# Two two-layer transformer blocks: mixed attention, MLP, gating, windowed attention, retention

A Trainium2 kernel in Tile, and a series of changes to it. Each change is traced through the code, then its result is given.

The kernel runs `block1` and then `block2`, two layers each, over 256 tokens held as two tiles of 128 partitions. `Weights.load` brings a weight slab into `raw` by DMA, then ScalarE copies it into a `hi` part and a subtract on VectorE or GpSimd leaves the remainder in `lo`. TensorE forms each product with these weights from three matmuls, hi by hi, lo by hi and hi by lo, accumulated in PSUM banks. Attention generators wait in `self.side`, and `tick` advances the first two of them between matmuls, while `self.late` holds closures that `flush` runs at set points. Tile orders the engines by the data dependences, by the slots of each tag and, for pinned instructions, by program order.

## The inputs

The reference program's inputs, by name, type and shape:

~~~text
x: float32 [1, 256, 1024]
p: float32 [2, 1, 256, 256]
positions: int32 [1, 256]
w_in: float32 [2, 1024, 3404]
b_forget: float32 [2, 4]
lambda_q1: float32 [2, 32]
lambda_k1: float32 [2, 32]
lambda_q2: float32 [2, 32]
lambda_k2: float32 [2, 32]
diff_subln: float32 [2, 64]
sinks: float32 [2, 4]
w_out: float32 [2, 1024, 1024]
norm_pre_mix: float32 [2, 1024]
norm_post_mix: float32 [2, 1024]
norm_pre_mlp: float32 [2, 1024]
norm_post_mlp: float32 [2, 1024]
w_mlp_up: float32 [2, 1024, 4096]
w_mlp_down: float32 [2, 4096, 1024]
w_ple_proj: float32 [2, 256, 1024]
w_ple_gate: float32 [2, 1024, 1024]
rel_bias_2: float32 [32, 18]
w_in_2: float32 [2, 1024, 11648]
b_in_2: float32 [2, 11648]
w_attn_proj_2: float32 [2, 384, 1024]
w_ret_proj_2: float32 [2, 2048, 1024]
w_out_2: float32 [2, 1024, 1024]
ln1_g_2: float32 [2, 1024]
ln1_b_2: float32 [2, 1024]
w_ffn_gate_2: float32 [2, 1024, 2816]
w_ffn_up_2: float32 [2, 1024, 2816]
w_ffn_down_2: float32 [2, 2816, 1024]
ln2_g_2: float32 [2, 1024]
ln2_b_2: float32 [2, 1024]
~~~

## The kernel

This version passes the check below. Parts that the changes do not touch are left out, as marked.

~~~python
import math
from contextlib import ExitStack
import numpy as np
import concourse.bass as bass
import concourse.tile as tile
from concourse import mybir
from concourse._compat import with_exitstack
F32 = mybir.dt.float32
F32R = mybir.dt.float32r
I32 = mybir.dt.int32
AF = mybir.ActivationFunctionType
ALU = mybir.AluOpType
AX = mybir.AxisListType
P = 128
D = 1024
S = 256
DEPTH = 2
NT = S // P
KT = D // P
D_IN = 3404
D_FF = 4096
D_PLE = 256
TOPK = 64
EPS = 1e-6
NEG = -1e30
GONE = -3e38
LAM_INIT = [0.8 - 0.6 * math.exp(-0.3 * i) for i in range(DEPTH)]
TWO_PI = 2.0 * math.pi
N_GROUPS = 3
GROUP_HEADS = 6
RET_HEADS = 4
D_FF_2 = 2816
ALPHA = (2 * DEPTH) ** 0.25
LN_EPS = 1e-5
GN_EPS = 1e-5
# ... lines 36 to 68 left out
class Weights:
    def __init__(self, tc, ctx, raw_bufs, part_bufs):
        self.nc = tc.nc
        self.raw = ctx.enter_context(tc.tile_pool(name="wraw", bufs=raw_bufs))
        self.hi = ctx.enter_context(tc.tile_pool(name="whi", bufs=part_bufs))
        self.lo = ctx.enter_context(tc.tile_pool(name="wlo", bufs=part_bufs))
        self.lo_engines = [tc.nc.vector]
        self.n = 0
    def load(self, w, kt0, nk, c0, nc_):
        nc = self.nc
        raw = self.raw.tile([P, 2048], F32, name="wraw", tag="wraw")
        rv = raw[:, : nk * nc_].rearrange("p (k c) -> p k c", k=nk)
        per = max(1, min(nk, 1024 // nc_))
        step = per if self.n < 4 else nk
        for k in range(0, nk, step):
            nc.sync.dma_start(rv[:, k:k + step], w[(kt0 + k) * P:(kt0 + min(k + step, nk)) * P, c0:c0 + nc_].rearrange(
                "(k p) c -> p k c", p=P))
        parts = []
        for k0 in range(0, nk, per):
            kn = min(per, nk - k0)
            hi = self.hi.tile([P, 1024], F32R, name="whi", tag="whi")
            lo = self.lo.tile([P, 1024], F32R, name="wlo", tag="wlo")
            n = kn * nc_
            src = raw[:, k0 * nc_:k0 * nc_ + n]
            nc.scalar.activation(hi[:, :n], src, AF.Copy)
            eng = self.lo_engines[self.n % len(self.lo_engines)]
            self.n += 1
            eng.tensor_tensor(lo[:, :n], src, hi[:, :n].bitcast(F32), op=ALU.subtract)
            parts.append((hi, lo))
        def get(kt):
            j, r = divmod(kt - kt0, per)
            hi, lo = parts[j]
            return hi[:, r * nc_:(r + 1) * nc_], lo[:, r * nc_:(r + 1) * nc_]
        return get
    def rows(self, w, k0, nk):
        gets = [self.load(w, k, min(2, k0 + nk - k), 0, 1024) for k in range(k0, k0 + nk, 2)]
        return lambda kt: gets[(kt - k0) // 2](kt)
    def cols(self, w, c0, n, nk=KT):
        per = min(nk, 2048 // n)
        gets = [self.load(w, k0, min(per, nk - k0), c0, n) for k0 in range(0, nk, per)]
        return lambda kt: gets[kt // per](kt)
class Net:
    def __init__(self, ctx, tc, a, out):
        self.tc, self.nc, self.a, self.out, self.ctx = tc, tc.nc, a, out, ctx
        pool = lambda name, bufs, **k: ctx.enter_context(tc.tile_pool(name=name, bufs=bufs, **k))
# ... lines 114 to 118 left out
        self.w = Weights(tc, ctx, 2, 6)
        self.side = []
        self.late = []
        self.ident = self.keep.tile([P, P], F32, name="ident")
        self.mhalf = self.keep.tile([P, 4], F32, name="mhalf")
        self.nc.gpsimd.memset(self.mhalf, -0.5)
        self.X = [self.keep.tile([P, D], F32, name=f"x{t}") for t in range(NT)]
    def push(self, gen):
        self.side.append(gen)
    def tick(self, n=1, active=2):
        for _ in range(n):
            for gen in self.side[:active]:
                if next(gen, self) is self:
                    self.side.remove(gen)
    def pin(self, ins):
        self.tc.keep_in_program_order(ins)
    def flush(self):
        while self.late:
            self.late.pop(0)()
    def until(self, *gens):
        while any(g in self.side for g in gens):
            self.tick()
    def drain(self):
        while self.side:
            self.tick()
    def bank(self, pool=None):
        return (pool or self.at).tile([P, 512], F32, name="bank", tag="bank")
    def load_const(self, key):
        src = self.a[key]
        t = self.const.tile(list(src.shape), F32, name="c_" + key, tag="c_" + key)
        self.nc.gpsimd.dma_start(t, src)
        return t
    def row(self, ap, eng=None):
        t = self.rows.tile([P, D], F32, name="row", tag="row")
        (eng or self.nc.gpsimd).dma_start(t, ap.partition_broadcast(P))
        return t
    def rsqrt(self, v, scale, eps):
        nc = self.nc
        n = v.shape[-1]
        y = self.small.tile([P, n], F32, name="ry", tag=f"ry{n}", bufs=6)
        nc.vector.tensor_scalar(y, v, scale, eps, op0=ALU.mult, op1=ALU.add)
        nc.gpsimd.tensor_tensor(y, y, self.mhalf[:, :n], op=ALU.pow)
        return y
    def split(self, src, hi, lo):
        self.nc.scalar.activation(hi, src, AF.Copy)
        self.nc.vector.tensor_tensor(lo, src, hi.bitcast(F32), op=ALU.subtract)
    def new_parts(self, nk, pool=None):
        pool = pool or self.parts
        return [tuple(pool.tile([P, 4, S], F32R, name=n, tag=n) for n in ("phi", "plo")) for _ in range(0, nk, 4)]
    @staticmethod
    def part(parts, kt):
        hi, lo = parts[kt // 4]
        return hi[:, kt % 4, :], lo[:, kt % 4, :]
    def transpose_in(self, src, parts, t, n, k0=0):
        nc = self.nc
        ps = self.bank()
        for j in range(n):
            nc.tensor.transpose(ps[:, j * P:(j + 1) * P], src[:, j * P:(j + 1) * P], self.ident)
        hi, lo = parts[k0 // 4]
        v = ps[:, :n * P].rearrange("p (k c) -> p k c", k=n)
        k0 %= 4
        self.split(v, hi[:, k0:k0 + n, t * P:(t + 1) * P], lo[:, k0:k0 + n, t * P:(t + 1) * P])
    def mm_tok(self, ps, parts, t, kts, get, start=True, stop=True, kbase=0):
        nc = self.nc
        sl = slice(t * P, (t + 1) * P)
        for n, kt in enumerate(kts):
            xh, xl = self.part(parts, kt)
            wh, wl = get(kt + kbase)
            first, last = start and n == 0, stop and n == len(kts) - 1
            nc.tensor.matmul(ps, xh[:, sl], wh, start=first, stop=False)
            nc.tensor.matmul(ps, xl[:, sl], wh, start=False, stop=False)
            nc.tensor.matmul(ps, xh[:, sl], wl, start=False, stop=last)
            if n % 4 == 3 or n == len(kts) - 1:
                self.tick()
    def mm_pair(self, pss, parts, t, kts, get, start=True, stop=True, kbase=0, apart=0):
        nc = self.nc
        sl = slice(t * P, (t + 1) * P)
        kts = list(kts)
        n0 = len(kts) - apart
        steps = [(kt, (0, 1)) for kt in kts[:n0]] + [(kt, (j,)) for j in range(2) for kt in kts[n0:]]
        for n, (kt, js) in enumerate(steps):
            xh, xl = self.part(parts, kt)
            wh, wl = get(kt + kbase)
            for x, w, m in ((xh, wh, 0), (xl, wh, 1), (xh, wl, 2)):
                for j in js:
                    nc.tensor.matmul(pss[j], x[:, sl], w[:, j * 512:(j + 1) * 512], start=start and kt == kts[0] and m == 0,
                                     stop=stop and kt == kts[-1] and m == 2)
            if n % 2:
                self.tick()
    def mm_rows(self, pss, parts, get, nk=KT, start=True):
        n = min(6, nk)
        segs = [(0, 0, n), (1, 0, nk - n), (0, n, nk), (1, nk - n, nk)]
        for t, a, b in segs:
            if b > a:
                self.mm_pair(pss[t], parts, t, range(a, b), get, start and a == 0, b == nk, apart=2 if b == nk else 0)
            self.flush()
    def mm_dim(self, ps, parts, kts, get, c, start=True, stop=True, kbase=0, **kw):
        nc = self.nc
        for n, kt in enumerate(kts):
            xh, xl = self.part(parts, kt)
            wh, wl = get(kt + kbase)
            wh, wl = wh[:, c:c + P], wl[:, c:c + P]
            first, last = start and n == 0, stop and n == len(kts) - 1
            nc.tensor.matmul(ps, wh, xh, start=first, stop=False, **kw)
            nc.tensor.matmul(ps, wh, xl, start=False, stop=False, **kw)
            nc.tensor.matmul(ps, wl, xh, start=False, stop=last, **kw)
        self.tick()
    def square_sum(self, srcs, pin=False):
        ss = self.small.tile([P, len(srcs)], F32, name="ss", tag="ss")
        for j, s in enumerate(srcs):
            scr = self.wk.tile([P, 512], F32, name="sq", tag="w2")
            ins = self.nc.scalar.activation(scr[:, :s.shape[-1]], s, AF.Square, accum_out=ss[:, j:j + 1])
            if pin:
                self.pin(ins)
        return ss
    def total(self, ss):
        o = self.small.tile([P, 1], F32, name="tot", tag="tot")
        self.nc.vector.tensor_tensor(o, ss[:, 0:1], ss[:, 1:2], op=ALU.add)
        return o
    def tr_heads(self, dst, src, t, nb):
        ps = self.bank()
        for j in range(nb):
            self.nc.tensor.transpose(ps[:, j * P:(j + 1) * P], src[:, j * P:(j + 1) * P], self.ident)
        self.nc.scalar.activation(dst[:, :, t * P:(t + 1) * P],
                                  ps[:, :nb * P].rearrange("p (k c) -> p k c", k=nb), AF.Copy)
    def soft(self, t, qs, ks, add, scale, nh, rows, sm, nm, sink=None):
        nc = self.nc
        nk = (t + 1) * P
        mx = self.small.tile([P, nh], F32, name="mx", tag="mx")
        pr = self.wk.tile([P, 4, S], F32, name="pr", tag="w4")
# ... lines 249 to 260 left out
        else:
            nc.vector.scalar_tensor_tensor(nm, mx, scale, sink, op0=ALU.mult, op1=ALU.max)
            es = self.small.tile([P, nh], F32, name="es", tag="es")
# ... lines 264 to 272 left out
    def pv(self, t, pr, v, nh, done):
        nc = self.nc
        pts = []
        for kb in range(t + 1):
# ... lines 277 to 279 left out
            pt = self.wk.tile([P, 4, P], F32, name="pt", tag="pt")
# ... lines 281 to 288 left out
    def setup1(self):
        nc = self.nc
        freq, pos_i = self.freq, self.pos_i
        pos = self.const.tile([P, NT], F32, name="pos")
        self.pin(nc.vector.tensor_copy(pos, pos_i))
        n = 48
        ang = self.wk.tile([P, 2, NT, n], F32, name="ang", tag="sc")
        for t in range(NT):
            nc.vector.tensor_scalar(ang[:, 0, t], freq, pos[:, t:t + 1], None, op0=ALU.mult)
        k = self.const.tile([P, NT, n], F32, name="turns")
        magic = 1.5 * 2.0 ** 23
        nc.vector.tensor_scalar(k, ang[:, 0], 1.0 / TWO_PI, magic, op0=ALU.mult, op1=ALU.add)
        nc.vector.tensor_scalar(k, k, magic, None, op0=ALU.subtract)
        c1 = 6.28125
        c2 = float(np.float32(np.round((TWO_PI - c1) * 2 ** 20) / 2 ** 20))
# ... lines 304 to 309 left out
        sc = self.wk.tile([P, 2, NT, n], F32, name="sincos", tag="sc")
        nc.scalar.activation(sc, ang, AF.Sin)
        self.cs, self.sn = {}, {}
        for d, o in ((64, 0), (32, 32)):
            h = d // 2
            cs = self.const.tile([P, NT, d], F32, name=f"cs{d}")
            sn = self.const.tile([P, NT, d], F32, name=f"sn{d}")
# ... lines 317 to 321 left out
    def setup1b(self):
        nc = self.nc
        lq = self.lq
        le = self.const.tile([P, DEPTH, 2], F32, name="le")
        scr = self.const.tile([P, 32], F32, name="lscr")
        for i in range(DEPTH):
            for j in range(2):
                self.pin(nc.vector.scalar_tensor_tensor(
                    scr, lq[:, i, 2 * j, :], 1.0, lq[:, i, 2 * j + 1, :], op0=ALU.mult, op1=ALU.mult,
                    accum_out=le[:, i, j:j + 1]))
        nc.scalar.activation(le, le, AF.Exp)
        self.neglam = self.const.tile([P, DEPTH], F32, name="neglam")
        nc.vector.tensor_tensor(self.neglam, le[:, :, 1], le[:, :, 0], op=ALU.subtract)
        for i in range(DEPTH):
            nc.vector.tensor_scalar(self.neglam[:, i:i + 1], self.neglam[:, i:i + 1], -LAM_INIT[i], None, op0=ALU.add)
        for i in range(DEPTH):
            self.pin(nc.vector.tensor_scalar(
                self.subln[:, i, :], self.subln[:, i, :], 1.0 - LAM_INIT[i], None, op0=ALU.mult))
    def rope(self, dst, ps, d, t):
        nc = self.nc
        n = ps.shape[-1]
        h, H = d // 2, n // d
        cs, sn = self.csr[d][t], self.snr[d][t]
        v = self.wk.tile([P, 512], F32, name="rope", tag="w2")
        p3 = ps.rearrange("p (h e) -> p h e", e=d)
        u3 = dst.rearrange("p (h e) -> p h e", e=d)
        v3 = v[:, :n].rearrange("p (h e) -> p h e", e=d)
        bc = lambda x: x[:, None, :].to_broadcast([P, H, x.shape[-1]])
        nc.vector.tensor_tensor(u3, p3, bc(cs), op=ALU.mult)
        nc.vector.tensor_tensor(v3[:, :, :h], p3[:, :, h:], bc(sn[:, :h]), op=ALU.mult)
        nc.vector.tensor_tensor(v3[:, :, h:], p3[:, :, :h], bc(sn[:, h:]), op=ALU.mult)
        nc.vector.tensor_tensor(dst, dst, v[:, :n], op=ALU.add)
    def finish(self, po, sm, dst):
        nc = self.nc
        rs = self.small.tile([P, 4], F32, name="rsum", tag="rsum")
        nc.vector.reciprocal(rs, sm)
        nc.vector.tensor_tensor(dst.rearrange("p (h e) -> p h e", h=4), po.rearrange("p (h e) -> p h e", h=4),
                                rs[:, :, None].to_broadcast([P, 4, 64]), op=ALU.mult)
    @staticmethod
    def head(x, j, rows=64):
        return x[(j * rows) % P:(j * rows) % P + rows, (j * rows) // P, :]
    def attend(self, t, qT, kT, v, vhead, add, dst, sink=None):
        sm = self.small.tile([P, 4], F32, name="sm", tag="sm")
        nm = self.small.tile([P, 4], F32, name="nm", tag="nm")
        pr = self.soft(t, lambda h: self.head(qT, h)[:, t * P:(t + 1) * P], lambda h: self.head(kT, h)[:, :(t + 1) * P],
                       add, 0.125, 4, lambda h: h % 2, sm, nm, sink)
        yield
        yield from self.pv(t, pr, lambda kb, h: v[kb][:, vhead(h) * 64:vhead(h) * 64 + 64], 4,
                           lambda po: self.finish(po, sm, dst))
    def index(self, t, iqT, ikT, iw, out):
        nc, wk = self.nc, self.wk
        nk = (t + 1) * P
        cm = self.causal[:, S - nk:]
        score = wk.tile([P, S], F32, name="score", tag="sc")
        prev = cm
        for u in range(4):
            hp0, j = 2 * (u // 2), u % 2
            ps = self.bank()
            for n in range(2):
                nc.tensor.matmul(ps[:, n * S:n * S + nk], iqT[64 * j:64 * j + 64, hp0 + n, t * P:(t + 1) * P],
                                 ikT[64 * j:64 * j + 64, 0, :nk], start=True, stop=True)
            rl = wk.tile([P, 2, S], F32, name="rl", tag="w2")
            nc.scalar.activation(rl[:, :, :nk], ps.rearrange("p (j s) -> p j s", j=2)[:, :, :nk], AF.Relu)
            for n in range(2):
                h = 2 * (hp0 + n) + j
                nc.vector.scalar_tensor_tensor(score[:, :nk], rl[:, n, :nk], iw[:, h:h + 1], prev[:, :nk],
                                               op0=ALU.mult, op1=ALU.add)
                prev = score
            yield
        mx = self.small.tile([P, 8], F32, name="top", tag="top")
        for r in range(TOPK // 8):
            nc.vector.max(mx, score[:, :nk])
            nc.vector.match_replace(score[:, :nk], mx, score[:, :nk], GONE)
            if r % 2 == 1:
                yield
        nc.vector.tensor_scalar(score[:, :nk], score[:, :nk], GONE, NEG, op0=ALU.not_equal, op1=ALU.mult)
        nc.vector.tensor_tensor(score[:, :nk], score[:, :nk], cm, op=ALU.min)
        out[t] = score
    def chain(self, *gens):
        for g in gens:
            yield from g
    def differ(self, i, t, qT, kT, v, mix):
        nc, wk = self.nc, self.wk
        nk = (t + 1) * P
        cm = self.causal[:, S - nk:]
        df = wk.tile([P, 4, nk], F32, name="df", tag=f"df{t}")
        for u in range(2):
            sub = lambda h: 2 * u + h % 2 + 4 * (h // 2)
            sm = self.small.tile([P, 4], F32, name="sm", tag="sm")
            nm = self.small.tile([P, 4], F32, name="nm", tag="nm")
            pr = self.soft(t, lambda h: self.head(qT, sub(h), 32)[:, t * P:(t + 1) * P],
                           lambda h: self.head(kT, sub(h), 32)[:, :nk], lambda h: cm, 32 ** -0.5, 4, lambda h: h % 2,
                           sm, nm)
            yield
            rs = self.small.tile([P, 4], F32, name="rsum", tag="rsum")
            nc.vector.reciprocal(rs, sm)
            nc.vector.tensor_scalar(rs[:, 1:4:2], rs[:, 1:4:2], self.neglam[:, i:i + 1], None, op0=ALU.mult)
            for h in range(2):
                nc.vector.tensor_scalar(pr[:, 2 * h, :nk], pr[:, 2 * h, :nk], rs[:, 2 * h:2 * h + 1], None,
                                        op0=ALU.mult)
                nc.vector.scalar_tensor_tensor(df[:, u + 2 * h, :], pr[:, 2 * h + 1, :nk], rs[:, 2 * h + 1:2 * h + 2],
                                               pr[:, 2 * h, :nk], op0=ALU.mult, op1=ALU.add)
        yield
        def norm(po):
            o = wk.tile([P, 4, 64], F32, name="oc", tag="sc")
            sq = wk.tile([P, 4, 64], F32, name="ocs", tag="sc")
            p4 = po.rearrange("p (h e) -> p h e", h=4)
            nc.scalar.activation(o, p4, AF.Copy)
            nc.scalar.activation(sq, p4, AF.Square)
            v4 = self.small.tile([P, 4], F32, name="v4", tag="v4")
            nc.vector.tensor_reduce(v4, sq, axis=AX.X, op=ALU.add)
            r4 = self.rsqrt(v4, 1.0 / 64, EPS)
            nc.vector.tensor_tensor(o, o, r4[:, :, None].to_broadcast([P, 4, 64]), op=ALU.mult)
            nc.vector.tensor_tensor(mix[:, 512:768].rearrange("p (h e) -> p h e", h=4), o,
                                    self.subln[:, i, None, :].to_broadcast([P, 4, 64]), op=ALU.mult)
        yield from self.pv(t, df, lambda kb, h: v[kb][:, h * 64:h * 64 + 64], 4, norm)
    def layer1(self, i, xT):
# ... lines 439 to 442 left out
        def scale(t):
            rstd[t] = self.rsqrt(self.total(self.ssq[t]), 1.0 / D, EPS)
            for d in (64, 32):
                for src, dst in ((self.cs, self.csr), (self.sn, self.snr)):
                    m = wk.tile([P, d], F32, name=f"cr{d}", tag=f"cr{d}")
                    nc.vector.tensor_scalar(m, src[d][:, t, :], rstd[t], None, op0=ALU.mult)
                    dst[d].append(m)
# ... lines 450 to 454 left out
        self.late.append(lambda: scale(1))
        def proj(c0, n):
            get = self.w.cols(w_in, c0, n)
            res = []
            for t in range(NT):
                ps = self.bank(self.acc)[:, :n]
                self.mm_tok(ps, xT, t, range(KT), get)
                res.append(ps)
                self.flush()
            return res
        def keep(tag, ps, n, t):
            o = wk.tile([P, 256], F32, name=tag, tag=tag)[:, :n]
            nc.scalar.activation(o, ps, AF.Copy, scale=rstd[t])
            return o
        def roped(tag, pss, n, d):
            res = []
            for t in range(NT):
                o = wk.tile([P, 512 if n == 512 else 256], F32, name=tag, tag=tag)[:, :n]
                self.rope(o, pss[t], d, t)
                res.append(o)
            return res
        def qT_kT(q, k):
            res = [wk.tile([P, 2, S], F32, name=n, tag=n) for n in ("qT", "kT")]
            for t in range(NT):
                for dst, src in zip(res, (q, k)):
                    self.tr_heads(dst, src[t], t, 2)
            return res
        mix = [wk.tile([P, D], F32, name="mix", tag="mix") for _ in range(NT)]
# ... lines 483 to 485 left out
        iqT = wk.tile([P, 4, S], F32, name="iqT", tag="w4")
# ... lines 487 to 490 left out
        ikT = wk.tile([P, 1, S], F32, name="ikT", tag="ikT")
        iw, bq = [], []
        for t in range(NT):
            ik2 = wk.tile([P, 2, 64], F32, name="ik2", tag="ik2")
            nc.vector.tensor_copy(ik2, ik[t][:, None, :].to_broadcast([P, 2, 64]))
            self.tr_heads(ikT, ik2.rearrange("p a b -> p (a b)"), t, 1)
            o = self.small.tile([P, 8], F32, name="iw", tag="iw")
            nc.vector.tensor_scalar(o, ps[t][:, 64:72], rstd[t], 8 ** -0.5 * 64 ** -0.5, op0=ALU.mult, op1=ALU.mult)
            iw.append(o)
            bq.append(keep("bq", ps[t][:, 72:328], 256, t))
        sel = [None] * NT
        for t in range(NT):
            self.push(self.index(t, iqT, ikT, iw[t], sel))
        if i == 0:
            self.setup1b()
        self.pin(nc.scalar.preload_act_table_set("natural_log_exp_and_others"))
        self.w.lo_engines = [nc.vector, nc.gpsimd]
        ps = proj(0, 512)
        q = roped("rq", [p[:, :256] for p in ps], 256, 64)
        k = roped("rk", [p[:, 256:] for p in ps], 256, 64)
        qTa, kTa = qT_kT(q, k)
        ps = proj(512, 256)
        va = each(lambda t: keep("v", ps[t], 256, t))
        def att_a(t):
            yield from self.attend(t, qTa, kTa, va, lambda h: h, lambda h: sel[t][:, :(t + 1) * P], mix[t][:, 0:256])
# ... lines 516 to 519 left out
        for t in range(NT):
            z = self.small.tile([P, 4], F32, name="bz", tag="bz")
            e = self.small.tile([P, 4], F32, name="be", tag="be")
            o = self.small.tile([P, 4], F32, name="nlf", tag="nlf")
            nc.vector.scalar_tensor_tensor(z, ps[t][:, :4], rstd[t], self.bfor[:, i, :], op0=ALU.mult, op1=ALU.add)
            nc.vector.scalar_tensor_tensor(e, z, -1.0, z, op0=ALU.mult, op1=ALU.min)
            nc.scalar.activation(e, e, AF.Exp)
            nc.scalar.activation(e, e, AF.Ln, bias=1.0)
            nc.vector.tensor_scalar(z, z, 0.0, None, op0=ALU.min)
            nc.vector.tensor_tensor(o, e, z, op=ALU.subtract)
            nlf.append(o)
        cq = roped("rq", [p[:, 4:260] for p in ps], 256, 32)
        ps = proj(1608, 512)
        bk = each(lambda t: keep("bk", ps[t][:, :256], 256, t))
        vb = each(lambda t: keep("v", ps[t][:, 256:], 256, t))
        qTb, kTb = qT_kT(bq, bk)
        def att_b():
            pc = self.bank()
            nc.tensor.matmul(pc[:, 0:4], self.upper[:, :P], nlf[0], start=True, stop=True)
            nc.tensor.matmul(pc[:, 4:8], self.upper[:, P:], nlf[0], start=True, stop=False)
            nc.tensor.matmul(pc[:, 4:8], self.upper[:, :P], nlf[1], start=False, stop=True)
            ncum = self.small.tile([P, 2, 4], F32, name="ncum", tag="ncum")
            nc.vector.tensor_copy(ncum, pc[:, :8].rearrange("p (t h) -> p t h", t=2))
            dec = [wk.tile([P, 4, (t + 1) * P], F32, name="dec", tag=f"df{t}") for t in range(NT)]
# ... lines 544 to 558 left out
            for t in range(NT):
                yield from self.attend(t, qTb, kTb, vb, lambda h: h, lambda h: dec[t][:, h, :], mix[t][:, 256:512])
        gen_b = att_b()
        self.push(gen_b)
        ps = proj(2380, 512)
        ck = roped("rk", [p[:, :256] for p in ps], 256, 32)
        vc = each(lambda t: keep("v", ps[t][:, 256:], 256, t))
        qTc, kTc = qT_kT(cq, ck)
        for t in range(NT):
            self.push(self.differ(i, t, qTc, kTc, vc, mix[t]))
        ps = proj(2892, 512)
        dq = roped("rq", [p[:, :256] for p in ps], 256, 64)
        dk = roped("rk", [p[:, 256:384] for p in ps], 128, 64)
        vd = each(lambda t: keep("v", ps[t][:, 384:], 128, t))
        dk2 = []
        for t in range(NT):
            o = wk.tile([P, 2, 2, 64], F32, name="dk2", tag="rk")
            nc.vector.tensor_copy(o, dk[t].rearrange("p (g e) -> p g e", g=2)[:, :, None, :].to_broadcast([P, 2, 2, 64]))
            dk2.append(o.rearrange("p g a e -> p (g a e)"))
        qTd, kTd = qT_kT(dq, dk2)
        def att_d(t):
            yield from self.attend(t, qTd, kTd, vd, lambda h: h // 2, lambda h: self.window[:, S - (t + 1) * P:],
                                   mix[t][:, 768:1024], self.sink[:, i, :])
        for t in range(NT):
            self.push(att_d(t))
        gpost = self.row(a["norm_post_mix"][i])
        gmlp = self.row(a["norm_pre_mlp"][i])
        gboth = self.row(a["norm_post_mix"][i])
        nc.gpsimd.tensor_tensor(gboth, gboth, gmlp, op=ALU.mult)
        self.until(gen_a, gen_b)
        get = self.w.rows(a["w_out"][i], 0, KT)
        pss = [[self.bank(self.acc) for _ in range(2)] for _ in range(NT)]
        mT = self.new_parts(KT)
        for t in range(NT):
            self.transpose_in(mix[t][:, :512], mT, t, 4)
        for t in range(NT):
            self.mm_pair(pss[t], mT, t, range(4), get, stop=False)
        self.drain()
        xg = []
        self.transpose_in(mix[0][:, 512:], mT, 0, 4, 4)
        self.mm_pair(pss[0], mT, 0, range(4, 6), get, start=False, stop=False)
        self.transpose_in(mix[1][:, 512:], mT, 1, 4, 4)
        self.mm_pair(pss[0], mT, 0, range(6, 8), get, start=False, apart=2)
        self.mm_pair(pss[1], mT, 1, range(4, 8), get, start=False, apart=2)
        for t in range(NT):
            o = wk.tile([P, D], F32, name="xg", tag="mix")
            nc.gpsimd.tensor_tensor(o, X[t], gmlp, op=ALU.mult)
            xg.append(o)
        hT = self.new_parts(KT)
        def norm(t):
            ss = self.square_sum(pss[t])
            u = wk.tile([P, D], F32, name="u", tag="w4")
            for j in range(2):
                sl = slice(j * 512, (j + 1) * 512)
                nc.vector.tensor_tensor(u[:, sl], pss[t][j], gboth[:, sl], op=ALU.mult)
            r = self.rsqrt(self.total(ss), 1.0 / D, EPS)
            for j in range(2):
                sl = slice(j * 512, (j + 1) * 512)
                nc.vector.scalar_tensor_tensor(xg[t][:, sl], u[:, sl], r, xg[t][:, sl], op0=ALU.mult, op1=ALU.add)
                self.transpose_in(xg[t][:, sl], hT, t, 4, 4 * j)
            for j in range(2):
                sl = slice(j * 512, (j + 1) * 512)
                self.pin(nc.scalar.activation(u[:, sl], pss[t][j], AF.Copy, scale=r))
            us[t] = u
        def update(t):
            self.pin(nc.gpsimd.tensor_tensor(us[t], us[t], gpost, op=ALU.mult))
            nc.gpsimd.tensor_tensor(X[t], X[t], us[t], op=ALU.add)
        us = [None] * NT
        norm(0)
        self.late += [lambda: norm(1), lambda: update(0), lambda: update(1)]
        NG = D_FF // 512
        def up(f):
            get = self.w.cols(a["w_mlp_up"][i], f * 512, 512)
            rT = self.new_parts(4)
            if f == 0:
                for t in range(NT):
                    ps = self.bank()
                    self.mm_tok(ps, hT, t, range(KT), get)
                    self.flush()
                    r = wk.tile([P, 512], F32, name="rlu", tag="w2")
                    self.pin(nc.scalar.activation(r, ps, AF.Relu))
                    self.pin(nc.vector.tensor_tensor(r, ps, r, op=ALU.mult))
                    self.transpose_in(r, rT, t, 4)
                return rT
            hi, lo = rT[0]
            for c in (0, 2):
                ps = self.bank()
                for e in range(2):
                    self.mm_dim(ps[:, e * S:(e + 1) * S], hT, range(KT), get, (c + e) * P)
                r = wk.tile([P, 2, S], F32, name="rlu", tag="w2")
                rf = r.rearrange("p e c -> p (e c)")
                nc.scalar.activation(rf, ps, AF.Relu)
                nc.vector.tensor_tensor(rf, ps, rf, op=ALU.mult)
                self.split(r, hi[:, c:c + 2, :], lo[:, c:c + 2, :])
            return rT
        if i == 0:
            self.push(self.setup2())
# ... lines 656 to 658 left out
        for f in range(NG - 2):
            cur = up(f + 1)
            get = self.w.rows(a["w_mlp_down"][i], f * 4, 4)
            for t in range(NT):
                self.mm_pair(accs[t], prev, t, range(4), get, start=f == 0, stop=False, kbase=f * 4)
            prev = cur
            if f == 0:
                self.w.lo_engines = [nc.vector]
            if f == 2:
                ssq = [self.square_sum([X[t][:, :512], X[t][:, 512:]], True) for t in range(NT)]
        cur = up(NG - 1)
        get = self.w.rows(a["w_mlp_down"][i], 4 * NG - 8, 8)
        self.mm_rows(accs, prev + cur, lambda kt: get(4 * NG - 8 + kt), 8, start=False)
        pin = wk.tile([P, NT, D_PLE], F32, name="pin", tag="w2")
        nc.gpsimd.dma_start(pin, a["p"][i, 0].rearrange("(t p) d -> p t d", p=P))
        pT = self.new_parts(2)
        for t in range(NT):
            self.transpose_in(pin[:, t, :], pT, t, 2)
        xT = self.new_parts(KT)
        def norm_mlp(t):
            rr = self.small.tile([P, 2], F32, name="rr", tag="rr")
# ... lines 680 to 683 left out
            u = wk.tile([P, D], F32, name="u", tag="w4")
# ... lines 685 to 695 left out
        pp = [wk.tile([P, D], F32, name="pp", tag="mix") for _ in range(NT)]
# ... lines 697 to 710 left out
        def gated(t):
            for j in range(2):
                sl = slice(j * 512, (j + 1) * 512)
                s = wk.tile([P, 512], F32, name="sg", tag="w2")
# ... lines 715 to 722 left out
            if not last:
                self.ssq[t] = self.square_sum([X[t][:, :512], X[t][:, 512:]])
        gated(0)
        self.late.append(lambda: gated(1))
        return nT
    def begin(self):
        nc = self.nc
        g = self.rows.tile([P, D], F32, name="row", tag="row")
        half = [slice(0, 512), slice(512, 1024)]
        nc.gpsimd.dma_start(self.ident, self.a["ident"])
        self.pos_i = self.const.tile([P, NT], I32, name="pos_i")
        nc.gpsimd.dma_start(self.pos_i, self.a["positions"].rearrange("o (t p) -> p (o t)", p=P))
        self.freq = self.load_const("freq")
        def load(t):
            for sl in half:
                nc.sync.dma_start(self.X[t][:, sl], self.a["x"][0, t * P:(t + 1) * P, sl])
        load(0)
        for sl in half:
            nc.scalar.dma_start(g[:, sl], self.a["norm_pre_mix"][0, sl].partition_broadcast(P))
        self.lq = self.wk.tile([P, DEPTH, 4, 32], F32, name="lq", tag="sc")
        for j, nm in enumerate(("lambda_q1", "lambda_k1", "lambda_q2", "lambda_k2")):
            nc.gpsimd.dma_start(self.lq[:, :, j, :], self.a[nm].partition_broadcast(P))
        self.subln = self.const.tile([P, DEPTH, 64], F32, name="subln")
        nc.gpsimd.dma_start(self.subln, self.a["diff_subln"].partition_broadcast(P))
        self.causal = self.load_const("causal")
        self.bfor = self.const.tile([P, DEPTH, 4], F32, name="bfor")
        nc.gpsimd.dma_start(self.bfor, self.a["b_forget"].partition_broadcast(P))
        self.sink = self.const.tile([P, DEPTH, 4], F32, name="sink")
        nc.gpsimd.dma_start(self.sink, self.a["sinks"].partition_broadcast(P))
# ... lines 752 to 755 left out
        def take(t):
            for j, sl in enumerate(half):
                s = self.wk.tile([P, 512], F32, name="xg", tag="w2")
                nc.vector.tensor_tensor(s, self.X[t][:, sl], g[:, sl], op=ALU.mult)
                self.transpose_in(s, xT, t, 4, 4 * j)
            self.ssq[t] = self.square_sum([self.X[t][:, sl] for sl in half])
# ... lines 762 to 764 left out
    def block1(self, depth=DEPTH):
        b = dict(w2=5, w4=3, sc=4, rq=4, rk=4, bq=2, bk=2, v=6, cr64=4, cr32=4, qT=2, kT=2, mix=2, ikT=1, ik2=1, pt=2,
                 df0=1, df1=1)
        with self.tc.tile_pool(name="const1", bufs=1) as self.const, Tags(self.tc, "wk1", b) as self.wk:
# ... lines 769 to 773 left out
    def setup2(self):
        nc, a = self.nc, self.a
        self.biasd = [self.dram.tile([GROUP_HEADS, P, 384], F32, name=f"biasd{g}") for g in range(N_GROUPS)]
        rb = self.const.tile([32, 18], F32, name="rb")
        nc.gpsimd.dma_start(rb, a["rel_bias_2"])
        for g in range(N_GROUPS):
            bk = self.wk.tile([32, 384], F32, name="bk", tag="w2")
            nc.gpsimd.dma_start(bk, a["buckets"][:, g, :])
            rc = self.wk.tile([6, 384], F32, name="rc", tag="w2")
            nc.gpsimd.dma_start(rc, a["reach"][:, g, :])
            yield
            ps = self.bank()[:6, :384]
            nc.tensor.matmul(ps, rb[:, g * 6:(g + 1) * 6], bk, start=True, stop=True)
            nc.vector.tensor_tensor(rc, ps, rc, op=ALU.add)
            nc.gpsimd.dma_start(self.biasd[g], rc[:, None, :].to_broadcast([GROUP_HEADS, P, 384]))
            yield
    def layer_norm(self, t, halves, g, b, after):
        nc = self.nc
        y = self.X[t]
        st = self.small.tile([P, 2, 6], F32, name="bst", tag="bst")
# ... lines 794 to 797 left out
        mv = self.small.tile([P, 2], F32, name="mv", tag="mv")
# ... lines 799 to 816 left out
    def mix_groups(self, t, og, sm, nm, yT):
        nc, wk = self.nc, self.wk
        lse = self.small.tile([P, 3, 6], F32, name="lse", tag="lse")
        nc.scalar.activation(lse, sm, AF.Ln)
        nc.vector.tensor_tensor(lse, lse, nm, op=ALU.subtract)
        m = self.small.tile([P, 6], F32, name="lm", tag="lm")
# ... lines 823 to 826 left out
        z = self.small.tile([P, 6], F32, name="lz", tag="lz")
        nc.vector.tensor_tensor(z, lse[:, 0, :], lse[:, 1, :], op=ALU.add)
        nc.vector.tensor_tensor(z, z, lse[:, 2, :], op=ALU.add)
        d = self.small.tile([P, 3, 6], F32, name="ld", tag="ld")
# ... lines 831 to 839 left out
    def layer2(self, l, xT):
        nc, a, wk, X = self.nc, self.a, self.wk, self.X
        w_in, b_in = a["w_in_2"][l], a["b_in_2"][l]
        QA, KA, VA, QR, KR, VR, GR, GA, GB = 0, 1152, 2304, 3456, 4480, 5504, 7552, 9600, 10624
        NB = 11648 // P
        btmp = wk.tile([NB, P], F32, name="btmp", tag="sc")
# ... lines 846 to 848 left out
        bT = wk.tile([P, NB], F32, name="bT", tag="bT")
        nc.vector.tensor_copy(bT, ps[:, :NB])
        bias = lambda c: bT[:, c // P:c // P + 1]
        def dim_cols(c0, dst):
            get = self.w.cols(w_in, c0, 384)
            for j in range(3):
                ps = self.bank(self.acc)[:, :S]
                self.mm_dim(ps, xT, range(KT), get, j * P)
                nc.scalar.activation(dst[:, j, :], ps, AF.Identity, bias=bias(c0 + j * P))
        self.pin(nc.scalar.preload_act_table_set("natural_log_exp_and_others"))
        og = [[None] * NT for _ in range(N_GROUPS)]
        sms = [self.small.tile([P, 3, 6], F32, name="sms", tag="sms") for _ in range(NT)]
        nms = [self.small.tile([P, 3, 6], F32, name="nms", tag="nms") for _ in range(NT)]
        for g in range(N_GROUPS):
            br = wk.tile([P, 512], F32, name="bva", tag="bv")[:, :384]
            nc.gpsimd.dma_start(br, b_in[VA + 384 * g:VA + 384 * (g + 1)].partition_broadcast(P))
            tab = wk.tile([P, 6, S], F32, name="tab", tag="tab")
            base = self.biasd[g]
# ... lines 867 to 870 left out
            for t in range(NT):
# ... lines 872 to 874 left out
                o = wk.tile([P, 512], F32, name="va", tag="v")[:, :384]
                nc.vector.tensor_tensor(o, ps, br, op=ALU.add)
                v.append(o)
            qT = wk.tile([P, 3, S], F32, name="qaT", tag="qaT")
            kT = wk.tile([P, 3, S], F32, name="kaT", tag="kaT")
            dim_cols(QA + 384 * g, qT)
            dim_cols(KA + 384 * g, kT)
            for t in range(NT):
                og[g][t] = wk.tile([P, 6, 64], F32, name="og", tag="og")
# ... lines 884 to 888 left out
        R = [dict() for _ in range(RET_HEADS)]
        cs, sn = self.retcs[:, 0, :], self.retcs[:, 1, :]
        def ret_qk(h):
            r = R[h]
            r["dec"] = wk.tile([P, S], F32, name="dec", tag="dec")
            nc.gpsimd.dma_start(r["dec"], a["decay"][:, h, :])
            r["bv"] = wk.tile([P, 512], F32, name="bvr", tag="bv")
            nc.gpsimd.dma_start(r["bv"], b_in[VR + 512 * h:VR + 512 * (h + 1)].partition_broadcast(P))
            for key, c0 in (("q", QR), ("k", KR)):
# ... lines 898 to 903 left out
                o = wk.tile([P, 2, S], F32, name="rot", tag="rot")
                u = wk.tile([P, 2, S], F32, name="rou", tag="pt")
# ... lines 906 to 912 left out
        def ret_v(h):
# ... lines 914 to 916 left out
            for t in range(NT):
                ps = self.bank()
                self.mm_tok(ps, xT, t, range(KT), get)
                o = wk.tile([P, 512], F32, name="vr", tag="v")
                nc.vector.tensor_tensor(o, ps, r["bv"], op=ALU.add)
                r["v"].append(o)
                if t == 0:
                    r["sc"] = []
                    for kb in range(NT):
# ... lines 926 to 930 left out
                        s = wk.tile([P, S], F32, name="sc", tag="sc")
                        nc.vector.tensor_tensor(s[:, :n], ps[:, :n], r["dec"][:, :n], op=ALU.mult)
                        r["sc"].append(s)
        def ret_out(h):
            r = R[h]
            r["y"] = []
            for t in range(NT):
# ... lines 938 to 941 left out
                st = self.small.tile([P, 6], F32, name="gst", tag="gst")
                mv = self.small.tile([P, 2], F32, name="mv", tag="mv")
# ... lines 944 to 946 left out
                nb = self.small.tile([P, 1], F32, name="nb", tag="nb")
                nc.vector.scalar_tensor_tensor(nb, mv[:, 0:1], -1.0, rs, op0=ALU.mult, op1=ALU.mult)
                y = wk.tile([P, 512], F32, name="yr", tag="yr")
                nc.scalar.activation(y, ps, AF.Identity, scale=rs, bias=nb)
                r["y"].append(y)
        def ret_gate(h):
            r = R[h]
            r["g"] = wk.tile([P, 4, S], F32, name="sgr", tag="sgr")
# ... lines 955 to 959 left out
        def ret_gated(h):
# ... lines 961 to 963 left out
            for t in range(NT):
# ... lines 965 to 967 left out
                z = wk.tile([P, 4, P], F32, name="yz", tag="pt")
# ... lines 969 to 972 left out
        def ret_proj(h):
            if h == 0:
                rp.extend(self.bank(self.acc) for _ in range(4))
            gw = self.w.rows(a["w_ret_proj_2"][l], h * 4, 4)
            for c in range(8):
                self.mm_dim(rp[c // 2][:, (c % 2) * S:(c % 2 + 1) * S], R[h]["yb"], range(4), gw, c * P,
                            start=h == 0 and c % 2 == 0, stop=h == RET_HEADS - 1, kbase=h * 4, skip_group_check=True)
# ... lines 980 to 992 left out
        for c2 in range(4):
            s = wk.tile([P, 2, 2, S], F32, name="gate", tag="w4")
# ... lines 995 to 1025 left out
        def ff(f0):
# ... lines 1027 to 1030 left out
            if f0 == 0:
# ... lines 1032 to 1036 left out
                for t in range(NT):
                    s = wk.tile([P, 512], F32, name="fs", tag="yr")
# ... lines 1039 to 1041 left out
            else:
                for c in range(0, n // P, 2):
# ... lines 1044 to 1047 left out
                    s = wk.tile([P, 2, S], F32, name="fs", tag="yr")
# ... lines 1049 to 1070 left out
        def after(t, j):
            sl = slice(j * 512, (j + 1) * 512)
            if last:
                nc.sync.dma_start(self.out[0, t * P:(t + 1) * P, sl], X[t][:, sl])
            else:
                self.transpose_in(X[t][:, sl], nT, t, 4, 4 * j)
# ... lines 1077 to 1080 left out
    def block2(self, xT, depth=DEPTH):
        b = dict(v=4, bv=1, tab=1, qaT=1, kaT=1, og=6, w4=2, pt=2, rot=3, dec=1, sc=3, yr=2, sgr=1, bT=1, retcs=1, phi=2, plo=2)
        with Tags(self.tc, "wk2", b) as self.wk:
            self.retcs = self.wk.tile([P, 2, S], F32, name="retcs", tag="retcs")
# ... lines 1085 to 1088 left out
    def run(self, d1=DEPTH, d2=DEPTH):
        with self.tc.tile_pool(name="parts", bufs=5) as self.parts, \
                self.tc.tile_pool(name="dram", bufs=1, space=bass.MemoryType.DRAM) as self.dram:
            xT = self.block1(d1)
            self.block2(xT, d2)
class Tags:
    def __init__(self, tc, name, bufs):
        self.guard, self.bufs = tc.tile_pool(name=name, bufs=1, reuse_waits="tile"), bufs
    def __enter__(self):
        self.pool = self.guard.__enter__()
        return self
    def __exit__(self, *args):
        return self.guard.__exit__(*args)
    def tile(self, shape, dtype, name, tag):
        return self.pool.tile(shape, dtype, name=name, tag=tag, bufs=self.bufs[tag])
@with_exitstack
def kernel_body(ctx: ExitStack, tc: tile.TileContext, a, out: bass.AP):
    Net(ctx, tc, a, out).run()
_INS = ['x', 'p', 'positions', 'w_in', 'b_forget', 'lambda_q1', 'lambda_k1', 'lambda_q2', 'lambda_k2',
# ... lines 1108 to 1111 left out
_OUTS = [((1, S, D), 'float32')]
def kernel(**inputs):
# ... lines 1114 to 1120 left out
    def add(name, label, value):
        value = _np.ascontiguousarray(value)
        arrays[label] = value
        args[name] = nc.dram_tensor(label, value.shape, _mybir.dt.from_np(value.dtype), kind="ExternalInput").ap()
# ... lines 1125 to 1129 left out
    out = nc.dram_tensor("out_0_dram", shape, _mybir.dt.from_np(_np.dtype(dtype)), kind="ExternalOutput").ap()
# ... lines 1131 to 1135 left out
~~~

## The check

Each version is built for the chip and then run in the instruction-level simulator with its race detector on. The run must end, and the outputs must be finite and agree with the reference within bounds. A version can fail by a data race (a PSUM bank conflict among them), a semaphore race, a deadlock, NaN or inf, wrong values, a read of memory that it has not written, or a refusal by the build. The simulator fills memory that was never written with NaN and refuses most reads of bytes that still belong to an earlier tile. Tile gives a tile its slot at its first write; tiles of one tag take their slots in the order in which the code first writes them, while other ready work may be reordered; a deadlock over slots is found when the kernel is built.

## Change 1, to the kernel above

This one passes the check and is taken as given; a later change starts from it.

~~~diff
--- before.py
+++ after.py
@@ -78,11 +78,8 @@
         nc = self.nc
         raw = self.raw.tile([P, 2048], F32, name="wraw", tag="wraw")
         rv = raw[:, : nk * nc_].rearrange("p (k c) -> p k c", k=nk)
+        nc.sync.dma_start(rv, w[kt0 * P:(kt0 + nk) * P, c0:c0 + nc_].rearrange("(k p) c -> p k c", p=P))
         per = max(1, min(nk, 1024 // nc_))
-        step = per if self.n < 4 else nk
-        for k in range(0, nk, step):
-            nc.sync.dma_start(rv[:, k:k + step], w[(kt0 + k) * P:(kt0 + min(k + step, nk)) * P, c0:c0 + nc_].rearrange(
-                "(k p) c -> p k c", p=P))
         parts = []
         for k0 in range(0, nk, per):
             kn = min(per, nk - k0)
~~~

## Change 2, on top of change 1

~~~diff
--- before.py
+++ after.py
@@ -287,7 +287,7 @@
         nc = self.nc
         freq, pos_i = self.freq, self.pos_i
         pos = self.const.tile([P, NT], F32, name="pos")
-        self.pin(nc.vector.tensor_copy(pos, pos_i))
+        nc.vector.tensor_copy(pos, pos_i)
         n = 48
         ang = self.wk.tile([P, 2, NT, n], F32, name="ang", tag="sc")
         for t in range(NT):
@@ -576,12 +576,12 @@
         def att_d(t):
             yield from self.attend(t, qTd, kTd, vd, lambda h: h // 2, lambda h: self.window[:, S - (t + 1) * P:],
                                    mix[t][:, 768:1024], self.sink[:, i, :])
-        for t in range(NT):
-            self.push(att_d(t))
+        self.push(self.chain(*each(att_d)))
         gpost = self.row(a["norm_post_mix"][i])
         gmlp = self.row(a["norm_pre_mlp"][i])
         gboth = self.row(a["norm_post_mix"][i])
         nc.gpsimd.tensor_tensor(gboth, gboth, gmlp, op=ALU.mult)
+        self.w.lo_engines = [nc.vector]
         self.until(gen_a, gen_b)
         get = self.w.rows(a["w_out"][i], 0, KT)
         pss = [[self.bank(self.acc) for _ in range(2)] for _ in range(NT)]
@@ -615,7 +615,7 @@
                 self.transpose_in(xg[t][:, sl], hT, t, 4, 4 * j)
             for j in range(2):
                 sl = slice(j * 512, (j + 1) * 512)
-                self.pin(nc.scalar.activation(u[:, sl], pss[t][j], AF.Copy, scale=r))
+                nc.scalar.activation(u[:, sl], pss[t][j], AF.Copy, scale=r)
             us[t] = u
         def update(t):
             self.pin(nc.gpsimd.tensor_tensor(us[t], us[t], gpost, op=ALU.mult))
@@ -633,7 +633,7 @@
                     self.mm_tok(ps, hT, t, range(KT), get)
                     self.flush()
                     r = wk.tile([P, 512], F32, name="rlu", tag="w2")
-                    self.pin(nc.scalar.activation(r, ps, AF.Relu))
+                    nc.scalar.activation(r, ps, AF.Relu)
                     self.pin(nc.vector.tensor_tensor(r, ps, r, op=ALU.mult))
                     self.transpose_in(r, rT, t, 4)
                 return rT
@@ -659,8 +659,8 @@
             for t in range(NT):
                 self.mm_pair(accs[t], prev, t, range(4), get, start=f == 0, stop=False, kbase=f * 4)
             prev = cur
-            if f == 0:
-                self.w.lo_engines = [nc.vector]
+            if f == 1 and i == 0:
+                self.push(self.setup2())
             if f == 2:
                 ssq = [self.square_sum([X[t][:, :512], X[t][:, 512:]], True) for t in range(NT)]
         cur = up(NG - 1)
@@ -736,6 +736,7 @@
         load(0)
         for sl in half:
             nc.scalar.dma_start(g[:, sl], self.a["norm_pre_mix"][0, sl].partition_broadcast(P))
+        nc.scalar.dma_start(self.ident, self.a["ident"])
         self.lq = self.wk.tile([P, DEPTH, 4, 32], F32, name="lq", tag="sc")
         for j, nm in enumerate(("lambda_q1", "lambda_k1", "lambda_q2", "lambda_k2")):
             nc.gpsimd.dma_start(self.lq[:, :, j, :], self.a[nm].partition_broadcast(P))
~~~

The change unpins three instructions, chains the `att_d` generators, moves the `lo_engines` reset earlier, and adds a second push of `setup2` and a second load of `ident`. Two things are to be checked: whether both runs of `setup2` can share the slot of `rb` and leave `biasd` complete, and whether the unpinned instructions on `pos`, `u` and `r` still get their operands and slots in any order.

`self.drain()` empties `self.side` before the first `setup2` is pushed. That run issues its last write on its sixth `next` and ends on the seventh. `up(0)` ticks four times, and at `f == 0` `up(1)` and the two `mm_pair` calls tick eight times more, so the run is over before `f == 1`. The second run wants an `rb` tile of the same name from a pool with `bufs=1`, and new `biasd` tiles. The three matmuls on `rb` are already issued, so its slot passes on. The eight ticks of `f == 2` finish the run, and `self.biasd` names the new, complete set.

The multiplies into `ang` depend on `pos`, and its copy depends on `pos_i`. `u` gets its slot at the multiply by `gboth`; the unpinned Copy overwrites a half only after `scalar_tensor_tensor` has read it. `r` is first written by the Relu, from a finished `ps`, in one of five `w2` slots. Tile tracks these dependences without a pin. `drain` still runs both `att_d` generators to their end before `mix[0][:, 512:]` is transposed, and `nc.vector` was already one of the two `lo_engines`. The two loads of `ident` write equal bytes, and the transposes depend on both.

Verdict: it passes the check.

Result: the version passed the check.

## Change 3, on top of change 2

~~~diff
--- before.py
+++ after.py
@@ -659,8 +659,6 @@
             for t in range(NT):
                 self.mm_pair(accs[t], prev, t, range(4), get, start=f == 0, stop=False, kbase=f * 4)
             prev = cur
-            if f == 1 and i == 0:
-                self.push(self.setup2())
             if f == 2:
                 ssq = [self.square_sum([X[t][:, :512], X[t][:, 512:]], True) for t in range(NT)]
         cur = up(NG - 1)
@@ -726,7 +724,6 @@
         nc = self.nc
         g = self.rows.tile([P, D], F32, name="row", tag="row")
         half = [slice(0, 512), slice(512, 1024)]
-        nc.gpsimd.dma_start(self.ident, self.a["ident"])
         self.pos_i = self.const.tile([P, NT], I32, name="pos_i")
         nc.gpsimd.dma_start(self.pos_i, self.a["positions"].rearrange("o (t p) -> p (o t)", p=P))
         self.freq = self.load_const("freq")
~~~

The change removes the push of `setup2` at `f == 1` and the `ident` load on the `gpsimd` queue, leaving the push before `up(0)` and the load on the `scalar` queue. Two things are to be checked: whether the remaining `setup2` run fills every `biasd` tile before `layer2` reads it, and whether the remaining load writes `ident` before the first `transpose_in` uses it.

`if i == 0:` still pushes `setup2` before `prev = up(0)`, and `self.drain()` has emptied `self.side`, so every tick advances this generator. It yields twice per group: the second, fourth and sixth `next` issue the DMA into `self.biasd[g]` for groups 0, 1 and 2, and the seventh ends it. `up(0)` ticks twice in each of two `mm_tok` calls, and `up(1)` ticks once in each of four `mm_dim` calls. These eight ticks already issue all three writes. `run` calls `block2` only after `block1` returns, so `base = self.biasd[g]` names written tiles, and reads through it depend on those DMAs.

`self.ident` is a [128, 128] tile, and `nc.scalar.dma_start(self.ident, self.a["ident"])` fills all of it. The line stands in `begin` ahead of `take`, whose `transpose_in` passes `self.ident` to `nc.tensor.transpose`. Tile therefore holds the transpose for the transfer's completion. The Trainium skill's page on DMA calls the completion semaphore the ordering that an author has, so which queue issues the load does not matter.

Verdict: it passes the check.

Result: the version passed the check.

## Change 4, to the kernel above

~~~diff
--- before.py
+++ after.py
@@ -73,6 +73,7 @@
         self.hi = ctx.enter_context(tc.tile_pool(name="whi", bufs=part_bufs))
         self.lo = ctx.enter_context(tc.tile_pool(name="wlo", bufs=part_bufs))
         self.lo_engines = [tc.nc.vector]
+        self.tc, self.pinned = tc, False
         self.n = 0
     def load(self, w, kt0, nk, c0, nc_):
         nc = self.nc
@@ -93,7 +94,9 @@
             nc.scalar.activation(hi[:, :n], src, AF.Copy)
             eng = self.lo_engines[self.n % len(self.lo_engines)]
             self.n += 1
-            eng.tensor_tensor(lo[:, :n], src, hi[:, :n].bitcast(F32), op=ALU.subtract)
+            ins = eng.tensor_tensor(lo[:, :n], src, hi[:, :n].bitcast(F32), op=ALU.subtract)
+            if self.pinned:
+                self.tc.keep_in_program_order(ins)
             parts.append((hi, lo))
         def get(kt):
             j, r = divmod(kt - kt0, per)
@@ -564,8 +567,9 @@
         ck = roped("rk", [p[:, :256] for p in ps], 256, 32)
         vc = each(lambda t: keep("v", ps[t][:, 256:], 256, t))
         qTc, kTc = qT_kT(cq, ck)
-        for t in range(NT):
-            self.push(self.differ(i, t, qTc, kTc, vc, mix[t]))
+        gen_c = [self.differ(i, t, qTc, kTc, vc, mix[t]) for t in range(NT)]
+        for gen in gen_c:
+            self.push(gen)
         ps = proj(2892, 512)
         dq = roped("rq", [p[:, :256] for p in ps], 256, 64)
         dk = roped("rk", [p[:, 256:384] for p in ps], 128, 64)
@@ -579,31 +583,33 @@
         def att_d(t):
             yield from self.attend(t, qTd, kTd, vd, lambda h: h // 2, lambda h: self.window[:, S - (t + 1) * P:],
                                    mix[t][:, 768:1024], self.sink[:, i, :])
-        for t in range(NT):
-            self.push(att_d(t))
+        gen_d = [att_d(t) for t in range(NT)]
+        for gen in gen_d:
+            self.push(gen)
         gpost = self.row(a["norm_post_mix"][i])
         gmlp = self.row(a["norm_pre_mlp"][i])
         gboth = self.row(a["norm_post_mix"][i])
         nc.gpsimd.tensor_tensor(gboth, gboth, gmlp, op=ALU.mult)
         self.until(gen_a, gen_b)
         get = self.w.rows(a["w_out"][i], 0, KT)
+        self.w.lo_engines = [nc.vector]
         pss = [[self.bank(self.acc) for _ in range(2)] for _ in range(NT)]
         mT = self.new_parts(KT)
         for t in range(NT):
             self.transpose_in(mix[t][:, :512], mT, t, 4)
-        for t in range(NT):
-            self.mm_pair(pss[t], mT, t, range(4), get, stop=False)
-        self.drain()
-        xg = []
+        self.side.sort(key=lambda gen: gen in (gen_c[1], gen_d[1]))
+        self.mm_pair(pss[0], mT, 0, range(4), get, stop=False)
+        self.until(gen_c[0], gen_d[0])
         self.transpose_in(mix[0][:, 512:], mT, 0, 4, 4)
         self.mm_pair(pss[0], mT, 0, range(4, 6), get, start=False, stop=False)
-        self.transpose_in(mix[1][:, 512:], mT, 1, 4, 4)
+        self.mm_pair(pss[1], mT, 1, range(2), get, stop=False)
         self.mm_pair(pss[0], mT, 0, range(6, 8), get, start=False, apart=2)
-        self.mm_pair(pss[1], mT, 1, range(4, 8), get, start=False, apart=2)
-        for t in range(NT):
+        xg = []
+        def gain(t):
             o = wk.tile([P, D], F32, name="xg", tag="mix")
             nc.gpsimd.tensor_tensor(o, X[t], gmlp, op=ALU.mult)
             xg.append(o)
+        gain(0)
         hT = self.new_parts(KT)
         def norm(t):
             ss = self.square_sum(pss[t])
@@ -625,10 +631,22 @@
             nc.gpsimd.tensor_tensor(X[t], X[t], us[t], op=ALU.add)
         us = [None] * NT
         norm(0)
-        self.late += [lambda: norm(1), lambda: update(0), lambda: update(1)]
+        self.mm_pair(pss[1], mT, 1, range(2, 4), get, start=False, stop=False)
+        self.drain()
+        self.transpose_in(mix[1][:, 512:], mT, 1, 4, 4)
+        self.mm_pair(pss[1], mT, 1, range(4, 8), get, start=False, apart=2)
+        gain(1)
+        self.late += [lambda: norm(1), lambda: up_weights(1), lambda: update(0), lambda: update(1)]
         NG = D_FF // 512
+        def up_weights(f):
+            self.w.pinned = f == 1
+            gets[f] = self.w.cols(a["w_mlp_up"][i], f * 512, 512)
+            self.w.pinned = False
+        gets = {}
         def up(f):
-            get = self.w.cols(a["w_mlp_up"][i], f * 512, 512)
+            if f not in gets:
+                up_weights(f)
+            get = gets[f]
             rT = self.new_parts(4)
             if f == 0:
                 for t in range(NT):
@@ -651,8 +669,6 @@
                 nc.vector.tensor_tensor(rf, ps, rf, op=ALU.mult)
                 self.split(r, hi[:, c:c + 2, :], lo[:, c:c + 2, :])
             return rT
-        if i == 0:
-            self.push(self.setup2())
         prev = up(0)
         gpost_mlp = self.row(a["norm_post_mlp"][i])
         accs = [[self.bank(self.acc) for _ in range(2)] for _ in range(NT)]
@@ -662,8 +678,8 @@
             for t in range(NT):
                 self.mm_pair(accs[t], prev, t, range(4), get, start=f == 0, stop=False, kbase=f * 4)
             prev = cur
-            if f == 0:
-                self.w.lo_engines = [nc.vector]
+            if f == 1 and i == 0:
+                self.push(self.setup2())
             if f == 2:
                 ssq = [self.square_sum([X[t][:, :512], X[t][:, 512:]], True) for t in range(NT)]
         cur = up(NG - 1)
@@ -778,7 +794,7 @@
         nc.gpsimd.dma_start(rb, a["rel_bias_2"])
         for g in range(N_GROUPS):
             bk = self.wk.tile([32, 384], F32, name="bk", tag="w2")
-            nc.gpsimd.dma_start(bk, a["buckets"][:, g, :])
+            self.pin(nc.gpsimd.dma_start(bk, a["buckets"][:, g, :]))
             rc = self.wk.tile([6, 384], F32, name="rc", tag="w2")
             nc.gpsimd.dma_start(rc, a["reach"][:, g, :])
             yield
~~~

The change starts `norm(0)` before the second token tile's attention is drained, loads the `up(1)` weights from `late` with pinned subtracts, and moves the `setup2` push to `f == 1`. Two things are to be checked: whether the six `whi` and `wlo` slots allow those early loads while `up(0)` still needs `gets[0]`, and whether the `w4` slots serve `u` beside `gen_c[1]` and `gen_d[1]`.

`gets[0]` is two loads of two parts, so it holds four of the six `whi` slots. Both `mm_tok` calls of `up(0)` read all four parts, so none is released before the second call runs. Between the two, `flush` runs `norm(1)` and then `up_weights(1)`, which wants four more parts. Two take the last slots, and the Copy into the third `hi` waits for the second `mm_tok`.

The third part's subtract reads that `hi` and is kept in program order on VectorE. Behind it stands the pinned `nc.vector.tensor_tensor(r, ps, r, op=ALU.mult)` of token tile 0. `transpose_in(r, rT, t, 4)` needs this `r` before it can write its `bank`. The `ps` of token tile 1 is a later tile of tag `bank`, and one tag is first written in code order, so the second `mm_tok` waits for those transposes. The circle is closed with all six slots held.

The three `w4` slots suffice: `u` of `norm(0)` holds one, and `gen_c[1]` and `gen_d[1]` each fill one `pr` at a time.

Verdict: it deadlocks.

Result: the version deadlocked.

~~~text
DeadlockException: Deadlock detected!
Tile whi_1874 (needed by I-1876, InstActivation from kernel.py::94) is waiting for a slot of tag 'whi' (without tag= or offset=, a tile's tag is its name) of pool 'whi' (bufs=6); all of that tag's slots are held by whi_1786, whi_1790, whi_1796, whi_1800, whi_1864, whi_1868.
Tile row_4925 (needed by I-4926, InstDMACopy from kernel.py::156) is waiting for a slot of tag 'row' (without tag= or offset=, a tile's tag is its name) of pool 'rows' (bufs=3); all of that tag's slots are held by row_1931, row_3547, row_4923.
Tile wraw_2057 (needed by I-2058, InstDMACopy from kernel.py::85) is waiting for a slot of tag 'wraw' (without tag= or offset=, a tile's tag is its name) of pool 'wraw' (bufs=2); all of that tag's slots are held by wraw_1872, wraw_2047.
[cut]
~~~
